# A change to a kernel

A Trainium2 kernel in raw Bass. Each change is traced through the code before it is run; then its result is given, and at the end why.

## The inputs

From the reference program:

~~~python
D_MODEL = 1024
BATCH = 1
SEQ = 128
DEPTH = 2
DEC_BATCH = 1
DEC_SEQ = 512
PAST_LEN = 256
GRID_W = 64
MLA_HEADS = D_MODEL // 128
MLA_NOPE = 64
MLA_ROPE = 32
MLA_V = 64
MLA_Q_RANK = 384
MLA_KV_RANK = 256
ROPE_BASE = 10000.0
Q_BLOCK = 128
HG_HEADS = D_MODEL // 256
HG_DK = 64
HG_DV = 64
HG_CHUNK = 16
HG_Z_CLIP = 60.0
MASK_NEG = -1e30
RW_HEADS = D_MODEL // 256
RW_HD = 64
RW_W_RANK = 64
RW_A_RANK = 64
RW_G_RANK = 128
RW_GN_EPS = 64e-5
N_EXPERTS = 16
EXPERT_FF = 1024
EC_FACTOR = 2
MLA_WIDTH = MLA_HEADS * MLA_V
HG_KW = HG_HEADS * HG_DK
HG_WIDTH = HG_HEADS * HG_DV
RW_WIDTH = RW_HEADS * RW_HD
MIX_WIDTH = MLA_WIDTH + HG_WIDTH + RW_WIDTH
MLA_COLS = MLA_Q_RANK + MLA_KV_RANK + MLA_ROPE
HG_COLS = 3 * HG_KW + 2 * HG_WIDTH
RW_COLS = 3 * RW_WIDTH + 2 * RW_W_RANK + 2 * RW_A_RANK + RW_G_RANK
IN_COLS = MLA_COLS + HG_COLS + RW_COLS
DEEPNORM_ALPHA = (2 * DEPTH) ** 0.25
DEEPNORM_BETA = (8 * DEPTH) ** -0.25
LN_EPS = 1e-5
RMS_EPS = 1e-6
~~~

The reference program's inputs, by name, type and shape:

~~~text
x_prompt: float32 [1, 128, 1024]
x_sample: float32 [1, 512, 1024]
cache_ckv: float32 [1, 2, 256, 256]
cache_krope: float32 [1, 2, 256, 32]
state_hgrn: float32 [1, 2, 2, 4, 64, 64]
state_rwkv: float32 [1, 2, 2, 4, 64, 64]
c: float32 [1, 1024]
c_ctx: float32 [1024]
ada_w: float32 [2, 1024, 6144]
ada_b: float32 [2, 6144]
w_in: float32 [2, 1024, 3104]
mla_q_norm: float32 [2, 384]
mla_w_uq: float32 [2, 384, 768]
mla_kv_norm: float32 [2, 256]
mla_w_ukv: float32 [2, 256, 1024]
hg_lb_logits: float32 [2, 2, 256]
hg_norm: float32 [2, 256]
rw_mu: float32 [2, 2, 1152]
rw_w0: float32 [2, 2, 256]
rw_w2: float32 [2, 2, 64, 256]
rw_a0: float32 [2, 2, 256]
rw_a2: float32 [2, 2, 64, 256]
rw_g2: float32 [2, 128, 256]
rw_k_k: float32 [2, 256]
rw_k_a: float32 [2, 256]
rw_r_k: float32 [2, 256]
rw_gn_w: float32 [2, 256]
rw_gn_b: float32 [2, 256]
w_out: float32 [2, 1024, 1024]
ln_g: float32 [2, 2, 1024]
ln_b: float32 [2, 2, 1024]
router: float32 [2, 1024, 16]
ex_w1: float32 [2, 16, 1024, 1024]
ex_w3: float32 [2, 16, 1024, 1024]
ex_w2: float32 [2, 16, 1024, 1024]
~~~

## The kernel

This version passes the check below. Parts that the changes do not touch are left out, as marked.

~~~python
from contextlib import ExitStack
import numpy as np
import concourse.bass as bass
from concourse import mybir
F32 = mybir.dt.float32
U32 = mybir.dt.uint32
ALU = mybir.AluOpType
ACT = mybir.ActivationFunctionType
AX = mybir.AxisListType.X
P = 128
DEPTH, DM, NPR, NSM = 2, 1024, 128, 512
NTOK = NPR + NSM
TILES = NTOK // P
KD = DM // P
PAST = 256
GRID_W = 64
NH, NOPE, ROPE, DV = 8, 64, 32, 64
QK = NOPE + ROPE
QR, KVR = 384, 256
MLA_COLS = QR + KVR + ROPE
HH, HD = 4, 64
HG0 = MLA_COLS
RW0 = HG0 + 5 * HH * HD
NRW = 9
NE, FF = 16, 1024
CAPS, CAPP = 2 * NSM // NE, 2 * NPR // NE
CAP = CAPS + CAPP
WIDE = 96
ORDER = (((0, CAPS, 0, 1), (CAPS, CAP, CAPS, 0)), ((0, CAPS, WIDE - CAPS, 1), (CAPS, CAP, 0, 0)))
C = 64
NCH = NTOK // C
LV = 7
ALPHA = float((2 * DEPTH) ** 0.25)
SCALE = float(QK) ** -0.5
PAD = NTOK + 3
TOKC = MLA_COLS + 2 * HH * HD
HGT = 6
# ... lines 38 to 40 left out
def constants():
# ... lines 42 to 50 left out
    hgm = m.transpose(2, 0, 1, 3).reshape(P, 2 * (LV + 1) * P)
    rwm = np.zeros((P, 2, P), np.float32)
    a, b = np.arange(C)[:, None], np.arange(C)[None, :]
    for d in range(2):
        strict, incl = ((a < b), (a <= b)) if d == 0 else ((a > b), (a >= b))
# ... lines 56 to 65 stand in the diff
    inv = (np.float32(10000.0) ** (-np.arange(quarter, dtype=np.float32) / np.float32(quarter))).astype(np.float32)
    ang = pos[:, :, None] * inv
    rope = np.zeros((QK, 2, NSM), np.float32)
    rope[:NOPE, 0] = 1.0
    rot = np.zeros((QK, ROPE), np.float32)
    for ax in range(2):
        for half in range(2):
            for q in range(quarter):
# ... lines 74 to 77 left out
                rot[NOPE + o, c] = 1.0 if half else -1.0
    reset = np.ones((P, 2, NTOK), np.float32)
    reset[:, 0, 0::C] = 0
    reset[:, 1, C - 1::C] = 0
# ... lines 82 to 88 stand in the diff
PC = {}
_n = 0
for _name, _w in (("qn", 3), ("mu0", 9), ("mu1", 9), ("w0", 4), ("a0", 4), ("kk", 2), ("ka", 2), ("rk", 2)):
    PC[_name] = _n
# ... lines 93 to 130 left out
class Chain:
    def __init__(self, eng, sem, at=0):
        self.eng, self.sem, self.n = eng, sem, at
    def add(self, ins):
        self.n += 1
        ins.then_inc(self.sem, 1)
        return self.n
    def join(self):
        self.eng.wait_ge(self.sem, self.n)
    def link(self, ins):
        self.add(ins)
        self.join()
def program(nc, d, o, taps=(), depth=DEPTH, stop=99):
    ctx = ExitStack()
    used = []
    with ctx:
        def sb(name, shape, dt=F32):
            return ctx.enter_context(nc.sbuf_tensor(name, shape, dt))
        def sem(name):
            s = ctx.enter_context(nc.semaphore(name))
            used.append(s)
            return s
        x = sb("x_sb", [P, TILES, DM])
# ... lines 154 to 160 stand in the diff
        reset = sb("reset_sb", [P, 2, NTOK])
        scT = sb("scT", [P, KD, 2])
        lball = sb("lball", [P, DEPTH, 4])
        lb = sb("lb_sb", [P, 4])
        oml = sb("oml", [P, 4])
# ... lines 166 to 169 left out
        arena = sb("arena", [P, 40600])
        ps = ctx.enter_context(nc.psum_tensor("ps", [P, 8, 512], F32))
        mod_d = nc.dram_tensor("mod_d", (2, 6, KD, P), F32, kind="Internal").ap()
        h2_d = nc.dram_tensor("h2_d", (NTOK, DM), F32, kind="Internal").ap()
        def part(at, *shape, rows=P, dt=F32):
            n = int(np.prod(shape))
            v = arena[0:rows, at:at + n]
            if dt != F32:
                v = v.bitcast(dt)
            if len(shape) > 1:
                names = "abcdef"[:len(shape)]
                v = v.rearrange(f"p ({' '.join(names)}) -> p {' '.join(names)}", **dict(zip(names, shape)))
            return v, at + n
        hT, a0 = part(0, KD, NTOK)
        mixT = hT
        hgT, a1 = part(a0, HGT, NTOK)
        rwT, a2 = part(a1, NRW, PAD)
# ... lines 187 to 194 left out
        S = {n: sem(n) for n in ("ld_const", "tap", "st_y")}
        S.update({n: ctx.enter_context(nc.semaphore(n)) for n in ("ld_x0", "ld_x1")})
        with nc.Block() as block:
            cv, z = part(0, KD, 2)
            lg, z = part(z, DEPTH, 4)
            tmp, z = part(z, 8, 4)
            @block.sync
            def _(sp):
                for dst, src in ((ident, "ident"), (blk, "blk"), (rot, "rot")):
# ... lines 204 to 210 stand in the diff
                sp.dma_start(lg.rearrange("p a b -> p (a b)"), d["lb"]).then_inc(S["ld_const"], 16)
                sp.dma_start(x[:, :, :], d["x"].rearrange("(t p) n -> p t n", p=P)).then_inc(S["ld_const"], 16)
                sp.wait_ge(S["ld_const"], 16 * 11)
            @block.scalar
            def _(act):
                a = chain("act", act)
                act.wait_ge(S["ld_const"], 176)
# ... lines 218 to 222 left out
            def _(dve):
                v = chain("dve", dve)
                dve.wait_ge(S["ld_const"], 176)
# ... lines 226 to 242 left out
        def clear_all():
# ... lines 244 to 247 left out
                    for s in used:
                        sp.sem_clear(s)
            nc.all_engine_barrier()
            for k in count:
# ... lines 252 to 258 stand in the diff
        e.a1, e.a2, e.FREE, e.chains, e.count, e.chain = a1, a2, FREE, chains, count, chain
        e.done = done
        clear_all()
        with nc.Fori(0, depth) as l:
# ... lines 263 to 296 left out
def phase_modulation(e):
    nc, d, l, S = e.nc, e.d, e.l, e.S
# ... lines 299 to 304 left out
    ps = e.ps
    with nc.Block() as block:
        @block.sync
        def _(sp):
            e.clear_last(sp)
            sp.dma_start(brow, d["ada_b"][l].rearrange("(o n) -> o n", o=1).to_broadcast([2, 6 * DM])).then_inc(S["ld_adab"], 16)
# ... lines 311 to 316 left out
            sp.dma_start(e.prow[:, :, :].rearrange("p a b -> p (a b)"),
                         d["prow"][l].rearrange("(o n) -> o n", o=1).to_broadcast([P, 1024])).then_inc(S["ld_par"], 16)
# ... lines 319 to 354 left out
def phase_project(e):
    nc, d, l, S, ps = e.nc, e.d, e.l, e.S, e.ps
# ... lines 357 to 364 left out
    with nc.Block() as block:
# ... lines 366 to 399 left out
        def place(n):
            kind, a, b = groups[n]
            if kind == "T":
                c0, c1 = (NPR, NTOK) if b else (0, NPR)
                dst = e.hgT[:, a, c0:c1] if a < HGT else e.rwT[:, a - HGT, pad_at(c0):pad_at(c0) + c1 - c0]
            else:
                c0, c1 = spans[b]
                dst = e.tok[:, a, c0:c1]
            return dst, ps[:, n % 8, 0:c1 - c0]
        @block.scalar
        def _(act):
            for n in range(0, len(groups), 2):
# ... lines 412 to 419 left out
                else:
                    dst, src = place(n)
# ... lines 422 to 424 left out
        def _(dve):
# ... lines 426 to 428 left out
            for n in range(1, len(groups), 2):
# ... lines 430 to 437 left out
                else:
                    dst, src = place(n)
# ... lines 440 to 447 left out
def phase_attention(e):
    nc, d, o, l, S, ps, tok = e.nc, e.d, e.o, e.l, e.S, e.ps, e.tok
# ... lines 450 to 468 left out
    units = [(h, t) for h in range(NH) for t in range(TILES)]
# ... lines 470 to 474 left out
    with nc.Block() as block:
# ... lines 476 to 510 left out
        def _(pe):
# ... lines 512 to 519 left out
            for t in range(KT):
                if t < TILES:
                    pe.wait_ge(S["kv_norm"], t + 1)
                    src = tok[:, t, QR:MLA_COLS]
                else:
                    src = cache[:, t - TILES, :]
# ... lines 526 to 600 left out
        def _(act):
# ... lines 602 to 608 left out
            for t in range(TILES):
                act.wait_ge(S["tq_ps"], t + 1)
                for k in range(3):
                    m = nc.scalar.activation(cqT[:, k, t * P:(t + 1) * P], ps[:, 2 * (t % 4), k * P:(k + 1) * P], ACT.Copy,
                                             scale=e.pcol[:, PC["qn"] + k:PC["qn"] + k + 1])
# ... lines 614 to 656 left out
        def _(dve):
# ... lines 658 to 702 left out
            for i, (h, t) in enumerate(units):
# ... lines 704 to 713 left out
                src = ps[:, 4:6, :].rearrange("p a b -> p (a b)")
# ... lines 715 to 721 left out
def phase_hgrn(e):
    nc, d, o, l, S, ps, tok = e.nc, e.d, e.o, e.l, e.S, e.ps, e.tok
# ... lines 724 to 728 left out
    for _ in range(2):
# ... lines 730 to 735 left out
    Sfin, z = e.part(z, 2, 2, HD)
# ... lines 737 to 741 left out
    units = [(0, 0), (0, 1), (1, 0), (4, 1), (2, 0), (3, 1), (3, 0), (2, 1), (4, 0), (1, 1)]
# ... lines 743 to 745 left out
        t, dr = units[u]
# ... lines 747 to 774 left out
    with nc.Block() as block:
# ... lines 776 to 828 left out
        def _(pe):
# ... lines 830 to 844 left out
            def out(i):
# ... lines 846 to 850 left out
                dst = ps[:, 4 + h % 2, hp * HD:(hp + 1) * HD]
# ... lines 852 to 895 left out
        def _(dve):
# ... lines 897 to 920 left out
            def collect(u):
# ... lines 922 to 926 left out
                for b in range(2):
                    src = ps[:, 4 + b, 0:2 * HD].rearrange("p (a v) -> p a v", a=2)
                    dst = oS[:, t, :].rearrange("p (a b v) -> p a b v", a=2, b=2)[:, :, b, :]
                    if seen:
                        nc.vector.tensor_tensor(dst, dst, src, ALU.add).then_inc(S["ou_sb"], 1)
                    else:
                        nc.vector.tensor_copy(dst, src).then_inc(S["ou_sb"], 1)
# ... lines 934 to 936 left out
            for u, (t, dr) in enumerate(units):
                nxt = run_levels(u + 1) if dr == 1 and u + 1 < U else None
                for h in range(HH):
# ... lines 940 to 943 left out
                    nc.vector.tensor_tensor(am[:, i % 2, :], ps[:, 2 * (i % 2):2 * (i % 2) + 2, :].rearrange("p a b -> p (a b)"),
                                            e.hgm[:, dr, :], ALU.mult).then_inc(S["at_sb"], 1)
                    if h == 0 and u:
                        collect(u - 1)
                    if h == 2 and (t, dr) not in last:
# ... lines 949 to 956 left out
                        src = ps[:, 7, 0:2 * HD].rearrange("p (a b) -> p a b", a=2)
                        if t == 0:
# ... lines 959 to 961 left out
                            dve.sem_inc(S["hg_state"], 1)
# ... lines 963 to 982 left out
            dve.sem_inc(S["hg_o"], 1)
# ... lines 984 to 990 left out
            v.link(nc.vector.reciprocal(ssq, ssq))
            nc.vector.tensor_tensor(ov, ov, ssq.rearrange("p (n o) -> p n o", o=1).to_broadcast([P, TILES * HH, HD]), ALU.mult
                                    ).then_inc(S["hg_on"], 1)
            e.done("dve", v)
# ... lines 995 to 1003 stand in the diff
    R = slice(0, NTOK)
    HI, LO = slice(C, P), slice(0, C)
    kk, z = e.part(e.a0, 2, NTOK)
    T, z = e.part(z, 3, NTOK)
    assert z <= e.a1
    KB, z = e.part(e.a1, 4, NCH, 2, C)
    assert z <= e.a2
# ... lines 1011 to 1034 stand in the diff
    wwa, z = e.part(z, 2, HH * HD)
    g2, z = e.part(z, HH * HD)
# ... lines 1037 to 1045 stand in the diff
        return pc[:, PC[name] + i:PC[name] + i + 1]
    def ck(c):
        return slice(C * c, C * c + C)
    def by_chunk(a):
        return a.rearrange("p (c t) -> p c t", t=C)
    lora = [(w, dr, pair, i) for w in range(2) for dr in range(2) for pair in range(2) for i in range(2)]
    with nc.Block() as block:
        @block.sync
        def _(sp):
            e.clear_last(sp)
            sp.dma_start(wwa, d["w_wa"][l]).then_inc(S["ld_rw"], 16)
            sp.dma_start(g2, d["w_g2"][l]).then_inc(S["ld_rw"], 16)
            sp.dma_start(S0, d["s_rw"][l].rearrange("d a p v -> p (d a) v")).then_inc(S["ld_rw"], 16)
            sp.wait_ge(S["rw_fin"], 1)
# ... lines 1060 to 1066 stand in the diff
            a = e.chain("act", act)
            act.wait_ge(S["rw_om"], 1)
            for c in range(NRW):
                for c0, c1 in cut:
# ... lines 1071 to 1078 left out
            for n, (w, dr, pair, i) in enumerate(lora):
                act.wait_ge(S["lo_ps"], n + 1)
                c0, c1 = cut[i]
                dst = by_chunk(AR[:, 2 * dr + pair, 0, c0:c1]) if w == 0 else KB[:, 2 * dr + pair, c0 // C:c1 // C, 1, :]
# ... lines 1083 to 1092 left out
            for dp in range(4):
                act.wait_ge(S["rw_E"], dp + 1)
                nc.scalar.activation(T[:, 2, R], T[:, 0, R], ACT.Exp, scale=-1.0).then_inc(S["rw_ex"], 1)
                nc.scalar.activation(AR[:, dp, 1, R], T[:, 0, R], ACT.Exp).then_inc(S["rw_ex"], 1)
                nc.scalar.activation(AR[:, dp, 0, R], AR[:, dp, 0, R], ACT.Exp).then_inc(S["rw_ex"], 1)
# ... lines 1098 to 1117 stand in the diff
            nc.scalar.activation(rs, rs, ACT.Sqrt, bias=e.eps[LO, 2:3], scale=1.0 / HD).then_inc(S["gn_rt"], 1)
            for k in range(2):
                act.wait_ge(S["ro_ps"], k + 1)
                nc.scalar.activation(e.mixT[:, 6 + k, :], ps[:, 2 * k:2 * k + 2, :].rearrange("p a b -> p (a b)")[:, 0:NTOK],
                                     ACT.Copy).then_inc(S["ro_ev"], 1)
            e.done("act", a)
        @block.gpsimd
        def _(pool):
            c = e.chain("pool", pool)
            for dp in range(4):
# ... lines 1128 to 1134 left out
                if dr == 0:
                    c.link(nc.gpsimd.tensor_copy(by_chunk(F[:, 6 + p, R]), KB[:, dp, :, 0, :]))
                else:
                    c.link(nc.gpsimd.tensor_tensor(by_chunk(F[:, 6 + p, R]), by_chunk(F[:, 6 + p, R]), KB[:, dp, :, 0, :], ALU.add))
                nc.gpsimd.tensor_tensor(KB[:, dp, :, 1, :], KB[:, dp, :, 1, :], by_chunk(kk[:, p, R]), ALU.mult).then_inc(S["rw_kd"], 1)
                pool.wait_ge(S["rw_kd"], dp + 1)
# ... lines 1141 to 1155 stand in the diff
        @block.tensor
        def _(pe):
            pe.wait_ge(S["ld_rw"], 48)
            pe.wait_ge(S["rw_th"], 1)
# ... lines 1160 to 1174 left out
                m.then_inc(S["vt_ps"], 1)
            for p in range(2):
                pe.wait_ge(S["rw_ksq"], p + 1)
                for i, (c0, c1) in enumerate(cut):
# ... lines 1179 to 1262 stand in the diff
                                         start=True, stop=True)
            m.then_inc(S["bo_ps"], 1)
            for c in range(NCH):
                m = nc.tensor.matmul(ps[LO, c // 2, (c % 2) * 256:(c % 2 + 1) * 256], F[:, 8, ck(c)], g2, start=True, stop=True)
            m.then_inc(S["ga_ps"], 1)
            pe.wait_ge(S["rw_out"], 1)
            for k in range(2):
# ... lines 1270 to 1272 left out
                m.then_inc(S["ro_ps"], 1)
        @block.vector
        def _(dve):
# ... lines 1276 to 1292 left out
            dve.sem_inc(S["rw_feat"], 1)
# ... lines 1294 to 1310 left out
            for dp in range(4):
# ... lines 1312 to 1314 left out
                if dp:
                    dve.wait_ge(S["rw_ex"], 3 * dp)
# ... lines 1317 to 1326 left out
                nc.vector.tensor_tensor(lw, T[:, 0, R], lw, ALU.subtract).then_inc(S["rw_E"], 1)
                dve.wait_ge(S["rw_E"], dp + 1)
                dve.wait_ge(S["rw_kd"], dp + 1)
                dve.wait_ge(S["rw_ex"], 3 * dp + 1)
                for w in range(2):
                    v.add(nc.vector.tensor_tensor(KB[:, dp, :, w, :], KB[:, dp, :, w, :], by_chunk(T[:, 2, R]), ALU.mult))
                dve.wait_ge(S["rw_ex"], 3 * dp + 2)
                v.add(nc.vector.tensor_tensor(AR[:, dp, 1, R], AR[:, dp, 1, R], F[:, p, R], ALU.mult))
                dve.wait_ge(S["rw_ex"], 3 * dp + 3)
                m = nc.vector.tensor_tensor(lw, lw, kk[:, p, R], ALU.mult)
                v.link(m)
                dve.sem_inc(S["rw_pre"], 1)
            v.link(nc.vector.tensor_tensor(G, end, mid, ALU.subtract))
            for dst, src, rows in ((slice(0, 1), slice(1, 2), (0, 2)), (slice(2, NCH - 1), slice(3, NCH), (0, 2)),
                                   (slice(1, 2), slice(0, 1), (2, 4)), (slice(3, NCH), slice(2, NCH - 1), (2, 4))):
# ... lines 1342 to 1423 stand in the diff
            v.link(nc.vector.reduce_sum(mu, yv, AX))
            v.link(nc.vector.tensor_scalar(mu, mu, 1.0 / HD, None, ALU.mult))
            v.link(nc.vector.tensor_tensor(yv, yv, col3(mu), ALU.subtract))
            dve.sem_inc(S["gn_c"], 1)
            dve.wait_ge(S["gn_sq"], 1)
            v.link(nc.vector.reduce_sum(rs, sq.rearrange("p (n v) -> p n v", v=HD), AX))
            dve.sem_inc(S["gn_var"], 1)
            dve.wait_ge(S["gn_rt"], 1)
# ... lines 1432 to 1435 left out
            dve.wait_ge(S["bo_ps"], 1)
# ... lines 1437 to 1440 left out
            dve.wait_ge(S["ga_ps"], 1)
            v.link(nc.vector.tensor_tensor(ys.rearrange("p c v -> p (c v)"), ys.rearrange("p c v -> p (c v)"),
                                           ps[LO, 0:5, :].rearrange("p a b -> p (a b)"), ALU.mult))
            dve.sem_inc(S["rw_out"], 1)
            e.done("dve", v)
def norm_steps(e, pre, src, brow, gb, y, st, src_ready, src_sem):
    nc, S, x = e.nc, e.S, e.x
    def vector(dve, v):
        dve.wait_ge(S[pre + "ld"], 32)
        for t in range(TILES):
# ... lines 1451 to 1459 left out
            if src_sem:
                dve.sem_inc(S[src_sem], 1)
# ... lines 1462 to 1466 left out
            dve.sem_inc(S[pre + "var"], 1)
# ... lines 1468 to 1470 left out
            dve.sem_inc(S[pre + "nm"], 1)
# ... lines 1472 to 1484 left out
    def loads(sp, which):
        d, l = e.d, e.l
        for g in range(2):
            sp.dma_start(brow[:, g, :], e.mod_d[g, 2 + 3 * which].rearrange("k p -> (k p)").rearrange("(o n) -> o n", o=1)
                         .to_broadcast([P, DM])).then_inc(S[pre + "ldg"], 16)
# ... lines 1490 to 1498 left out
    nc, d, l, S, ps = e.nc, e.d, e.l, e.S, e.ps
# ... lines 1500 to 1571 left out
    nc, d, l, S, ps = e.nc, e.d, e.l, e.S, e.ps
# ... lines 1573 to 1681 left out
def phase_experts(e):
    nc, d, l, S, ps = e.nc, e.d, e.l, e.S, e.ps
# ... lines 1684 to 1690 left out
    rows = (hA[:, :, 0:CAP], hB)
# ... lines 1692 to 1826 left out
            def add(i):
                for k, (t, h) in enumerate(blocks):
                    dve.wait_ge(S["sp_ps"], i * 10 + (k + 1))
                    nc.vector.tensor_tensor(yacc[:, t, h * 512:(h + 1) * 512], yacc[:, t, h * 512:(h + 1) * 512], ps[:, 6 + h, :],
                                            ALU.add).then_inc(S["sc_ev"], 1)
# ... lines 1832 to 1855 left out
    nc, S = e.nc, e.S
# ... lines 1857 to 1901 left out
~~~

## The check

Each version is built for the chip and then run in the instruction-level simulator with its race detector on. The run must end, and the outputs must be finite and agree with the reference within bounds. A version can fail by a data race, a semaphore race, a deadlock, NaN or inf, wrong values, a read of memory that it has not written, or a refusal by the build. The simulator fills memory that was never written with NaN and refuses most reads of bytes that still belong to an earlier tile.

## Change 1, to the kernel above

~~~diff
--- before.py
+++ after.py
@@ -56,10 +56,7 @@
         for r in range(2):
             rwm[r * C:(r + 1) * C, d, :C] = strict
             rwm[r * C:(r + 1) * C, d, C:] = incl
-    rwl = np.zeros((P, 2, 6, C), np.float32)
-    for d in range(2):
-        for j in range(6):
-            rwl[C:, d, j] = m[d, j + 1, :C, :C]
+    bds = m[:, 1:7].sum(1).transpose(2, 0, 1)
     blk = (s // C == t // C).astype(np.float32)
     quarter = ROPE // 4
     pos = np.stack([np.arange(NSM) // GRID_W, np.arange(NSM) % GRID_W], -1).astype(np.float32)
@@ -82,7 +79,7 @@
     iota = np.broadcast_to(np.arange(NTOK, dtype=np.float32), (P, NTOK))
     base = np.broadcast_to(np.where(np.arange(CAP) < CAPS, NPR, 0).astype(np.float32), (NE, CAP))
     return {
-        "ident": np.eye(P, dtype=np.float32), "hgm": hgm, "rwm": rwm.reshape(P, -1), "rwl": rwl.reshape(P, -1),
+        "ident": np.eye(P, dtype=np.float32), "hgm": hgm, "rwm": rwm.reshape(P, -1), "bds": bds.reshape(P, -1),
         "blk": blk, "rope": rope.reshape(QK, -1), "rot": rot, "reset": reset.reshape(P, -1), "iota": iota,
         "base": base,
     }
@@ -154,7 +151,7 @@
         ident = sb("ident_sb", [P, P])
         hgm = sb("hgm_sb", [P, 2, (LV + 1) * P])
         rwm = sb("rwm_sb", [P, 2, P])
-        rwl = sb("rwl_sb", [P, 2, 6, C])
+        bds = sb("bds_sb", [P, 2, P])
         blk = sb("blk_sb", [P, P])
         rope = sb("rope_sb", [QK, 2, NSM])
         rot = sb("rot_sb", [QK, ROPE])
@@ -204,7 +201,7 @@
                     sp.dma_start(dst[:, :], d[src]).then_inc(S["ld_const"], 16)
                 sp.dma_start(hgm[:, :, :].rearrange("p a b -> p (a b)"), d["hgm"]).then_inc(S["ld_const"], 16)
                 sp.dma_start(rwm[:, :, :].rearrange("p a b -> p (a b)"), d["rwm"]).then_inc(S["ld_const"], 16)
-                sp.dma_start(rwl[:, :, :, :].rearrange("p a b c -> p (a b c)"), d["rwl"]).then_inc(S["ld_const"], 16)
+                sp.dma_start(bds[:, :, :].rearrange("p a b -> p (a b)"), d["bds"]).then_inc(S["ld_const"], 16)
                 sp.dma_start(rope[:, :, :].rearrange("p a b -> p (a b)"), d["rope"]).then_inc(S["ld_const"], 16)
                 sp.dma_start(reset[:, :, :].rearrange("p a b -> p (a b)"), d["reset"]).then_inc(S["ld_const"], 16)
                 sp.dma_start(cv, d["cvec"]).then_inc(S["ld_const"], 16)
@@ -252,7 +249,7 @@
                 count[k] = 0
         e = Shared()
         e.nc, e.d, e.o, e.x, e.ident, e.hgm = nc, d, o, x, ident, hgm
-        e.rwm, e.rwl, e.blk, e.rope, e.rot, e.reset = rwm, rwl, blk, rope, rot, reset
+        e.rwm, e.bds, e.blk, e.rope, e.rot, e.reset = rwm, bds, blk, rope, rot, reset
         e.scT, e.lball, e.lb, e.oml, e.modc, e.pcol = scT, lball, lb, oml, modc, pcol
         e.prow, e.eps, e.ps, e.mod_d, e.h2_d, e.part = prow, eps, ps, mod_d, h2_d, part
         e.hT, e.mixT, e.hgT, e.rwT, e.tok, e.a0 = hT, mixT, hgT, rwT, tok, a0
@@ -995,9 +992,9 @@
 RWKV_SEMS = (
     "ld_rw", "rw_om", "rw_f0", "rw_feat", "rw_th", "rw_k0", "rw_ksq", "lo_ps", "lo_ev", "vt_ps", "vt_ev", "kn_ps",
     "rw_kmax", "rw_krt", "rw_kn", "rw_kd", "rw_bon", "rw_E", "rw_ex", "rw_pre", "rw_G0", "rw_G", "m_ps", "l_ps",
-    "kb_ps", "kb_sb", "mj", "x_new", "t1_ps", "t1_sb", "dy_ps", "dx_ps", "y_fin", "sm", "vz", "rh_ps", "rh_sb",
-    "u_ps", "u_sb", "rs_ps", "rs_ev", "y_ps", "y_ev", "rw_sfin", "fin_ps", "rw_fin", "st_rw", "gn_c", "gn_sq",
-    "gn_var", "gn_rt", "bo_ps", "ga_ps", "rw_out", "ro_ps", "ro_ev",
+    "kb_ps", "kb_sb", "mj", "t1_ps", "t1_sb", "sm", "vz", "rh_ps", "rh_sb", "u_ps", "u_sb", "rs_ps", "y_ps", "y_ev",
+    "rw_sfin", "fin_ps", "rw_fin", "st_rw", "gn_c", "gn_sq", "gn_var", "gn_rt", "bo_ps", "ga_ps", "rw_out", "ro_ps",
+    "ro_ev", "dxy_ps", "ls", "m_sb", "mt_ps", "mt_sb", "xy", "xy1",
 )
 def phase_rwkv(e):
     nc, d, o, l, S, ps = e.nc, e.d, e.o, e.l, e.S, e.ps
@@ -1011,24 +1008,30 @@
     F, z = e.part(e.a2, NRW, NTOK)
     AR, z = e.part(z, 4, 2, NTOK)
     Vc, z = e.part(z, NCH, HH * HD, rows=C)
-    ys, z = e.part(z, NCH, HH * HD, rows=C)
     VU, z = e.part(z, 2, 8, HD)
-    KBt, z = e.part(z, 2, 2, P)
-    M, z = e.part(z, 8, P)
-    Mj, z = e.part(z, 5, 8, C)
-    sq = Mj[LO].rearrange("p a b c -> p (a b c)")
-    X, z = e.part(z, 8, C)
-    Y, z = e.part(z, 8, C)
-    T1, z = e.part(z, 8, C)
-    RH, z = e.part(z, 8, C)
-    Sm, z = e.part(z, 4, HD)
-    Sn, z = e.part(z, 4, HD)
+    KBt, z = e.part(z, 2, 4, P)
+    RH, z = e.part(z, HH, HD)
+    Sm, z = e.part(z, 4, 2, HD)
+    Sn, z = e.part(z, 4, 2, HD)
     S0, z = e.part(z, 4, HD)
-    Sfin, z = e.part(z, 4, HD)
-    So, z = e.part(z, 2, 2, P, rows=C)
+    S0b, z = e.part(z, 4, 2, HD)
+    Sfin, z = e.part(z, 4, 2, HD)
+    yst0 = z
+    Yst, z = e.part(z, 2, TILES, HH, P)
+    sq, _ = e.part(yst0, NCH * HH * HD, rows=C)
+    Ms, z1 = e.part(e.a0, 2, HH, P)
+    Mj, z1 = e.part(z1, 2, 2, HH, P)
+    assert z1 <= e.a1
+    M, z1 = e.part(e.a0, 2, 8, P)
+    So, z1 = e.part(z1, 4, P)
+    assert z1 <= e.a1
+    X, z1 = e.part(e.a2, 2, HH, P)
+    T1, z1 = e.part(z1, 2, HH, P)
+    ys, _ = e.part(e.a2, NCH, HH * HD, rows=C)
     mid, z = e.part(z, 4, NCH)
     end, z = e.part(z, 4, NCH)
     G, z = e.part(z, 4, NCH)
+    Gb, z = e.part(z, 4, NCH, 2)
     om, z = e.part(z, NRW)
     mu, z = e.part(z, NCH * HH, rows=C)
     rs, z = e.part(z, NCH * HH, rows=C)
@@ -1037,9 +1040,11 @@
     assert z <= 40600, z
     cut = ((NPR, NTOK), (0, NPR))
     DECAY = -float(np.exp(-0.5))
-    units = [(par, dr, pair) for par in range(2) for dr in range(2) for pair in range(2)]
     steps = [(0, 1), (1, 0)] + [(2 + i, NCH - 1 - i) for i in range(NCH - 2)]
     NS = len(steps)
+    LVC = 5
+    def blockrow(c):
+        return slice(C * (c % 2), C * (c % 2) + C)
     first = (True, False) + (True,) * 4 + (False,) * 4
     pc = e.pcol
     def col(name, i):
@@ -1060,7 +1065,7 @@
             for dr in range(2):
                 for par in range(2):
                     sp.dma_start(o["n_rw"][0, l, dr].rearrange("(a b) v k -> b v a k", a=2)[par],
-                                 So[:, dr, :, par * HD:(par + 1) * HD]).then_inc(S["st_rw"], 16)
+                                 So[par * HD:(par + 1) * HD, 2 * dr:2 * dr + 2, par * HD:(par + 1) * HD]).then_inc(S["st_rw"], 16)
             sp.wait_ge(S["st_rw"], 64)
         @block.scalar
         def _(act):
@@ -1098,20 +1103,30 @@
             act.wait_ge(S["rw_G0"], 1)
             a.link(nc.scalar.activation(G, G, ACT.Exp))
             nc.scalar.activation(mid, mid, ACT.Exp).then_inc(S["rw_G"], 1)
-            for s in range(NS):
-                act.wait_ge(S["kb_ps"], s + 1)
-                if s:
-                    act.wait_ge(S["rs_ps"], s)
-                nc.scalar.activation(KBt, ps[:, 4, :].rearrange("p (a b c) -> p a b c", a=2, b=2), ACT.Copy).then_inc(S["kb_sb"], 1)
-                for j in range(5):
-                    n = 5 * s + j
-                    act.wait_ge(S["t1_ps"], n + 1)
-                    nc.scalar.activation(T1[HI], ps[HI, 5, :].rearrange("p (a b) -> p a b", a=8), ACT.Copy).then_inc(S["t1_sb"], 1)
-                act.wait_ge(S["u_ps"], s + 1)
-                nc.scalar.activation(VU[HI, s % 2], ps[HI, 5, :].rearrange("p (a b) -> p a b", a=8), ACT.Copy, scale=-1.0
-                                     ).then_inc(S["u_sb"], 1)
+            for t in range(TILES):
+                for ln in range(2):
+                    act.wait_ge(S["mt_ps"], 2 * t + ln + 1)
+                    if t:
+                        act.wait_ge(S["mj"], 2 * LVC * t)
+                    nc.scalar.activation(Ms[:, ln], ps[:, 6 + ln, :].rearrange("p (a b) -> p a b", a=HH), ACT.Copy
+                                         ).then_inc(S["mt_sb"], 1)
+                for j in range(LVC):
+                    for ln in range(2):
+                        act.wait_ge(S["t1_ps"], (LVC * t + j) * 2 + ln + 1)
+                        nc.scalar.activation(T1[:, ln], ps[:, 4 + ln, :].rearrange("p (a b) -> p a b", a=HH), ACT.Copy
+                                             ).then_inc(S["t1_sb"], 1)
+            for s in range(-1, NS):
+                if s >= 0:
+                    for dr in range(2):
+                        act.wait_ge(S["u_ps"], 2 * s + dr + 1)
+                        nc.scalar.activation(VU[HI, s % 2, 4 * dr:4 * dr + 4], ps[HI, 5 + dr, 0:4 * HD].rearrange("p (a b) -> p a b", a=4),
+                                             ACT.Copy, scale=-1.0).then_inc(S["u_sb"], 1)
+                if s + 1 < NS:
+                    act.wait_ge(S["kb_ps"], s + 2)
+                    nc.scalar.activation(KBt[:, (s + 1) % 2], ps[:, 4, :].rearrange("p (a b) -> p a b", a=4), ACT.Copy
+                                         ).then_inc(S["kb_sb"], 1)
             act.wait_ge(S["fin_ps"], 1)
-            nc.scalar.activation(So.rearrange("p a b c -> p (a b c)"), ps[LO, 6, :], ACT.Copy).then_inc(S["rw_fin"], 1)
+            nc.scalar.activation(So.rearrange("p a b -> p (a b)"), ps[:, 6, :], ACT.Copy).then_inc(S["rw_fin"], 1)
             act.wait_ge(S["gn_c"], 1)
             nc.scalar.activation(sq, ys.rearrange("p a b -> p (a b)"), ACT.Square).then_inc(S["gn_sq"], 1)
             act.wait_ge(S["gn_var"], 1)
@@ -1141,15 +1156,35 @@
             for p in range(2):
                 c.link(nc.gpsimd.tensor_tensor(F[:, 6 + p, R], F[:, 6 + p, R], F[:, p, R], ALU.mult))
                 nc.gpsimd.tensor_scalar(F[:, 6 + p, R], F[:, 6 + p, R], col("rk", p), None, ALU.mult).then_inc(S["rw_bon"], 1)
+            pool.wait_ge(S["rw_pre"], 4)
+            def masked(dst, src, dr, j):
+                return nc.gpsimd.tensor_tensor(dst, src, e.hgm[:, dr, (j + 1) * P:(j + 2) * P].rearrange("p (o n) -> p o n", o=1)
+                                               .to_broadcast([P, HH, P]), ALU.mult)
+            def next_mask(t, j, ln):
+                k = LVC * t + j
+                if k >= 2:
+                    pool.wait_ge(S["t1_ps"], 2 * (k - 2) + ln + 1)
+                masked(Mj[:, ln, k % 2], Ms[:, ln], ln, j + 1).then_inc(S["mj"], 1)
+            idn = e.ident[:, :].rearrange("p (o n) -> p o n", o=1).to_broadcast([P, HH, P])
+            for t in range(TILES):
+                for ln in range(2):
+                    pool.wait_ge(S["mt_sb"], 2 * t + ln + 1)
+                    c.add(masked(X[:, ln], T1[:, ln], 1 - ln, 0))
+                    c.link(masked(Yst[:, ln, t], Ms[:, ln], ln, 0))
+                    c.add(nc.gpsimd.tensor_tensor(X[:, ln], idn, X[:, ln], ALU.subtract))
+                    c.link(nc.gpsimd.tensor_tensor(Yst[:, ln, t], idn, Yst[:, ln, t], ALU.subtract))
+                    pool.sem_inc(S["xy1"], 1)
+                    next_mask(t, 0, ln)
+                for j in range(1, LVC):
+                    for ln in range(2):
+                        next_mask(t, j, ln)
             pool.wait_ge(S["vt_ev"], NCH // 2)
             for s, chunks in enumerate(steps):
                 if s >= 2:
-                    pool.wait_ge(S["y_ps"], 2 * (s - 1))
+                    pool.wait_ge(S["y_ps"], s - 1)
                 for dr in range(2):
-                    for par in range(2):
-                        c.add(nc.gpsimd.tensor_copy(
-                            VU[LO, s % 2, 4 * par + 2 * dr:4 * par + 2 * dr + 2, :],
-                            Vc[:, chunks[dr], :].rearrange("p (a b v) -> p a b v", a=2, b=2)[:, :, par, :]))
+                    c.add(nc.gpsimd.tensor_copy(VU[LO, s % 2, 4 * dr:4 * dr + 4, :],
+                                                Vc[:, chunks[dr], :].rearrange("p (a v) -> p a v", a=4)))
                 c.join()
                 nc.gpsimd.memset(VU[HI, s % 2], 0.0).then_inc(S["vz"], 1)
             e.done("pool", c)
@@ -1179,84 +1214,103 @@
                     m = nc.tensor.matmul(ps[:, 4 + 2 * p + i, 0:c1 - c0], e.blk[:, :], T[:, p, c0:c1], start=True, stop=True)
                     m.then_inc(S["kn_ps"], 1)
             pe.wait_ge(S["rw_pre"], 4)
+            for t in range(TILES):
+                for ln in range(2):
+                    if t:
+                        pe.wait_ge(S["xy"], 2 * (LVC * t - 1) + ln + 1)
+                    for par in range(2):
+                        for pair in range(2):
+                            r, dp = slice(HD * par, HD * par + HD), 2 * ln + pair
+                            m = nc.tensor.matmul(ps[:, 2 * ln + par, pair * P:(pair + 1) * P], AR[r, dp, 0, t * P:(t + 1) * P],
+                                                 KB[r, dp, 2 * t:2 * t + 2, 1, :], start=True, stop=True)
+                        m.then_inc(S["l_ps"], 1)
+                for ln in range(2):
+                    pe.wait_ge(S["ls"], 2 * t + ln + 1)
+                    for h in range(HH):
+                        m = nc.tensor.transpose(ps[:, 6 + ln, h * P:(h + 1) * P], T1[:, ln, h, :], e.ident[:, :])
+                    m.then_inc(S["mt_ps"], 1)
+                for j in range(LVC):
+                    for ln in range(2):
+                        n = (LVC * t + j) * 2 + ln
+                        if j == 0:
+                            pe.wait_ge(S["xy1"], 2 * t + ln + 1)
+                        else:
+                            pe.wait_ge(S["xy"], n - 1)
+                        pe.wait_ge(S["mj"], n + 1)
+                        for h in range(HH):
+                            m = nc.tensor.matmul(ps[:, 4 + ln, h * P:(h + 1) * P], Mj[:, ln, (LVC * t + j) % 2, h, :], X[:, ln, h, :],
+                                                 start=True, stop=True)
+                        m.then_inc(S["t1_ps"], 1)
+                    for ln in range(2):
+                        pe.wait_ge(S["t1_sb"], (LVC * t + j) * 2 + ln + 1)
+                        if j < LVC - 1:
+                            for h in range(HH):
+                                nc.tensor.matmul(ps[:, 2 * ln, h * P:(h + 1) * P], Yst[:, ln, t, h, :], T1[:, ln, h, :],
+                                                 start=True, stop=True)
+                        for h in range(HH):
+                            m = nc.tensor.matmul(ps[:, 2 * ln + 1, h * P:(h + 1) * P], T1[:, ln, h, :], Yst[:, ln, t, h, :],
+                                                 start=True, stop=True)
+                        m.then_inc(S["dxy_ps"], 1)
             pe.wait_ge(S["rw_G"], 1)
+            pe.wait_ge(S["xy"], 2 * LVC * TILES)
+            def matrices(s):
+                chunks = steps[s]
+                if s:
+                    pe.wait_ge(S["m_sb"], 4 * s)
+                    pe.wait_ge(S["kb_sb"], s)
+                for par in range(2):
+                    for dp in range(4):
+                        r, c = slice(HD * par, HD * par + HD), chunks[dp // 2]
+                        m = nc.tensor.matmul(ps[:, par, dp * P:(dp + 1) * P], KB[r, dp, c].rearrange("p a b -> p (a b)"),
+                                             AR[r, dp, :, ck(c)], start=True, stop=True)
+                    m.then_inc(S["m_ps"], 1)
+                for dp in range(4):
+                    m = nc.tensor.transpose(ps[:, 4, dp * P:(dp + 1) * P], KB[:, dp, chunks[dp // 2]].rearrange("p a b -> p (a b)"),
+                                            e.ident[:, :])
+                m.then_inc(S["kb_ps"], 1)
+            def with_state(dst, dp, c, w, s):
+                nc.tensor.matmul(dst, AR[:, dp, w, ck(c)], Sm[:, dp].rearrange("p a b -> p (a b)"), start=True, stop=False,
+                                 skip_group_check=True)
+                for par in range(2):
+                    u = 2 * dp + par
+                    m = nc.tensor.matmul(dst[:, par * HD:(par + 1) * HD], M[:, s % 2, u, w * C:(w + 1) * C], VU[:, s % 2, u, :],
+                                         start=False, stop=True, skip_group_check=True)
+                return m
+            matrices(0)
             for s, chunks in enumerate(steps):
+                pe.wait_ge(S["sm"], s + 1)
+                pe.wait_ge(S["vz"], s + 1)
+                pe.wait_ge(S["m_sb"], 4 * s + 4)
+                for dp in range(4):
+                    c = chunks[dp // 2]
+                    m = with_state(ps[blockrow(c), 2, (dp % 2) * P:(dp % 2 + 1) * P], dp, c, 0, s)
+                m.then_inc(S["rh_ps"], 1)
+                pe.wait_ge(S["rh_sb"], s + 1)
                 if s:
                     pe.wait_ge(S["y_ev"], s)
-                    pe.wait_ge(S["rh_sb"], s)
-                for u, (par, dr, pair) in enumerate(units):
-                    r, cc, dp = slice(HD * par, HD * par + HD), ck(chunks[dr]), 2 * dr + pair
-                    m = nc.tensor.matmul(ps[:, par, (u % 4) * P:(u % 4 + 1) * P], KB[r, dp, chunks[dr]].rearrange("p a b -> p (a b)"), AR[r, dp, :, cc],
-                                         start=True, stop=True)
-                    if u == 3:
-                        m.then_inc(S["m_ps"], 1)
-                m.then_inc(S["m_ps"], 1)
-                for u, (par, dr, pair) in enumerate(units):
-                    r, cc, dp = slice(HD * par, HD * par + HD), ck(chunks[dr]), 2 * dr + pair
-                    m = nc.tensor.matmul(ps[HI, 2 + par, (u % 4) * C:(u % 4 + 1) * C], AR[r, dp, 0, cc], KB[r, dp, chunks[dr], 1, :],
-                                         start=True, stop=True)
-                    if u == 3:
-                        m.then_inc(S["l_ps"], 1)
-                m.then_inc(S["l_ps"], 1)
-                if s:
-                    pe.wait_ge(S["rs_ev"], s)
+                for dr in range(2):
+                    c = chunks[dr]
+                    for h in range(HH):
+                        m = nc.tensor.matmul(ps[HI, 5 + dr, h * HD:(h + 1) * HD], Yst[blockrow(c), dr, c // 2, h, blockrow(c)],
+                                             RH[blockrow(c), h, :], start=True, stop=True)
+                    m.then_inc(S["u_ps"], 1)
+                if s + 1 < NS:
+                    matrices(s + 1)
+                pe.wait_ge(S["u_sb"], 2 * s + 2)
+                pe.wait_ge(S["kb_sb"], s + 1)
                 for dp in range(4):
-                    m = nc.tensor.transpose(ps[:, 4, dp * P:(dp + 1) * P], KB[:, dp, chunks[dp // 2]].rearrange("p a b -> p (a b)"), e.ident[:, :])
-                m.then_inc(S["kb_ps"], 1)
-                for j in range(5):
-                    n = 5 * s + j
-                    pe.wait_ge(S["x_new"], n + 1)
-                    pe.wait_ge(S["mj"], n + 1)
-                    if s and j == 0:
-                        pe.wait_ge(S["u_sb"], s)
-                    for u in range(8):
-                        m = nc.tensor.matmul(ps[HI, 5, u * C:(u + 1) * C], Mj[HI, j, u, :], X[HI, u, :], start=True, stop=True)
-                    m.then_inc(S["t1_ps"], 1)
-                    pe.wait_ge(S["t1_sb"], n + 1)
-                    for u in range(8):
-                        m = nc.tensor.matmul(ps[HI, 7, u * C:(u + 1) * C], T1[HI, u, :], Y[HI, u, :], start=True, stop=True)
-                    m.then_inc(S["dy_ps"], 1)
-                    if j < 4:
-                        for u in range(8):
-                            m = nc.tensor.matmul(ps[HI, 6, u * C:(u + 1) * C], Y[HI, u, :], T1[HI, u, :], start=True, stop=True)
-                        m.then_inc(S["dx_ps"], 1)
-                pe.wait_ge(S["sm"], s + 1)
-                pe.wait_ge(S["vz"], s + 1)
-                pe.wait_ge(S["y_fin"], s + 1)
-                for u, (par, dr, pair) in enumerate(units):
-                    r, cc, dp = slice(HD * par, HD * par + HD), ck(chunks[dr]), 2 * dr + pair
-                    dst = ps[HI, 2 + par, (u % 4) * C:(u % 4 + 1) * C]
-                    nc.tensor.matmul(dst, AR[r, dp, 0, cc], Sm[r, dp, :], start=True, stop=False)
-                    m = nc.tensor.matmul(dst, M[:, u, 0:C], VU[:, s % 2, u, :], start=False, stop=True)
-                    if u == 3:
-                        m.then_inc(S["rh_ps"], 1)
-                m.then_inc(S["rh_ps"], 1)
-                pe.wait_ge(S["rh_sb"], s + 1)
-                for u in range(8):
-                    m = nc.tensor.matmul(ps[HI, 5, u * C:(u + 1) * C], Y[HI, u, :], RH[HI, u, :], start=True, stop=True)
-                m.then_inc(S["u_ps"], 1)
-                pe.wait_ge(S["u_sb"], s + 1)
-                pe.wait_ge(S["kb_sb"], s + 1)
-                for u, (par, dr, pair) in enumerate(units):
-                    dp = 2 * dr + pair
-                    m = nc.tensor.matmul(ps[HD * par:HD * par + HD, 4, dp * HD:(dp + 1) * HD], KBt[:, dr, pair, par * HD:(par + 1) * HD],
-                                         VU[:, s % 2, u, :], start=True, stop=True)
+                    m = nc.tensor.matmul(ps[:, 7, dp * P:(dp + 1) * P], KBt[:, s % 2, dp, :],
+                                         VU[:, s % 2, 2 * dp:2 * dp + 2, :].rearrange("p a b -> p (a b)"), start=True, stop=True)
                 m.then_inc(S["rs_ps"], 1)
-                for u, (par, dr, pair) in enumerate(units):
-                    r, cc, dp = slice(HD * par, HD * par + HD), ck(chunks[dr]), 2 * dr + pair
-                    dst = ps[LO, par, (u % 4) * C:(u % 4 + 1) * C]
-                    nc.tensor.matmul(dst, AR[r, dp, 1, cc], Sm[r, dp, :], start=True, stop=False)
-                    m = nc.tensor.matmul(dst, M[:, u, C:P], VU[:, s % 2, u, :], start=False, stop=True)
-                    if u == 3:
-                        m.then_inc(S["y_ps"], 1)
+                for dp in range(4):
+                    m = with_state(ps[LO, 5, dp * P:(dp + 1) * P], dp, chunks[dp // 2], 1, s)
                 m.then_inc(S["y_ps"], 1)
             pe.wait_ge(S["rw_sfin"], 1)
             for dp in range(4):
-                m = nc.tensor.transpose(ps[LO, 6, dp * P:(dp + 1) * P], Sfin[:, dp, :], e.ident[:, :])
+                m = nc.tensor.transpose(ps[:, 6, dp * P:(dp + 1) * P], Sfin[:, dp].rearrange("p a b -> p (a b)"), e.ident[:, :])
             m.then_inc(S["fin_ps"], 1)
             pe.wait_ge(S["rw_bon"], 2)
             pe.wait_ge(S["y_ev"], NS)
-            pe.wait_ge(S["rs_ev"], NS)
             for c in range(NCH):
                 for p in range(2):
                     m = nc.tensor.matmul(ps[LO, 7, c * HH + 2 * p:c * HH + 2 * p + 2], F[:, 6 + p, ck(c)], e.blk[:, 0:P:C],
@@ -1342,82 +1396,73 @@
                 q = slice(*rows)
                 v.link(nc.vector.tensor_tensor(G[:, q, dst], G[:, q, dst], mid[:, q, src], ALU.add))
             dve.sem_inc(S["rw_G0"], 1)
-            v.link(nc.vector.memset(Sm, 0.0))
+            v.add(nc.vector.memset(Sm, 0.0))
+            v.add(nc.vector.memset(S0b, 0.0))
+            v.link(nc.vector.memset(Gb, 0.0))
             dve.wait_ge(S["rw_G"], 1)
             dve.wait_ge(S["ld_rw"], 48)
-            for dr, c in ((0, 2), (1, NCH - 1)):
-                v.link(nc.vector.tensor_tensor(S0[:, 2 * dr:2 * dr + 2, :], S0[:, 2 * dr:2 * dr + 2, :],
-                                               mid[:, 2 * dr:2 * dr + 2, c:c + 1].to_broadcast([P, 2, HD]), ALU.mult))
+            for par, r in enumerate((LO, HI)):
+                v.add(nc.vector.tensor_copy(Gb[r, :, :, par:par + 1], G[r].rearrange("p a (c o) -> p a c o", o=1)))
+                for dr, c in ((0, 2), (1, NCH - 1)):
+                    v.add(nc.vector.tensor_tensor(S0b[r, 2 * dr:2 * dr + 2, par, :], S0[r, 2 * dr:2 * dr + 2, :],
+                                                  mid[r, 2 * dr:2 * dr + 2, c:c + 1].to_broadcast([C, 2, HD]), ALU.mult))
+            v.join()
             dve.sem_inc(S["sm"], 1)
-            for s, chunks in enumerate(steps):
+            dve.wait_ge(S["rw_bon"], 2)
+            for t in range(TILES):
+                for ln in range(2):
+                    strict = e.bds[:, ln:ln + 1, :].to_broadcast([P, 2, P])
+                    for par in range(2):
+                        dve.wait_ge(S["l_ps"], 4 * t + 2 * ln + par + 1)
+                        dst = T1[:, ln].rearrange("p (a b) c -> p a b c", a=2)[:, :, par, :]
+                        v.add(nc.vector.tensor_tensor(dst, ps[:, 2 * ln + par, 0:2 * P].rearrange("p (a b) -> p a b", a=2), strict,
+                                                      ALU.mult))
+                    v.join()
+                    dve.sem_inc(S["ls"], 1)
+                for j in range(LVC):
+                    for ln in range(2):
+                        dve.wait_ge(S["dxy_ps"], (LVC * t + j) * 2 + ln + 1)
+                        if j < LVC - 1:
+                            v.add(nc.vector.tensor_tensor(X[:, ln], X[:, ln], ps[:, 2 * ln, :].rearrange("p (a b) -> p a b", a=HH),
+                                                          ALU.subtract))
+                        v.link(nc.vector.tensor_tensor(Yst[:, ln, t], Yst[:, ln, t],
+                                                       ps[:, 2 * ln + 1, :].rearrange("p (a b) -> p a b", a=HH), ALU.subtract))
+                        dve.sem_inc(S["xy"], 1)
+            def mask(s):
                 for par in range(2):
                     dve.wait_ge(S["m_ps"], 2 * s + par + 1)
-                    m = nc.vector.tensor_tensor(M[:, 4 * par:4 * par + 4, :].rearrange("p (a b) c -> p a b c", a=2),
-                                                ps[:, par, :].rearrange("p (a b c) -> p a b c", a=2, b=2),
-                                                e.rwm[:, :, :].rearrange("p a (o c) -> p a o c", o=1).to_broadcast([P, 2, 2, P]), ALU.mult)
-                    v.add(m)
-                v.join()
-                Mv = M[HI, :, 0:C]
-                def level(dr, j):
-                    return e.rwl[HI, dr, j:j + 1, :].to_broadcast([C, 2, C])
-                for j in range(5):
-                    for par in range(2):
-                        for dr in range(2):
-                            us = slice(4 * par + 2 * dr, 4 * par + 2 * dr + 2)
-                            m = nc.vector.tensor_tensor(Mj[HI, j, us, :], M[HI, us, 0:C], level(dr, j + 1), ALU.mult)
-                            v.add(m)
-                    v.join()
-                    dve.sem_inc(S["mj"], 1)
-                    if j == 0:
-                        for par in range(2):
-                            for dr in range(2):
-                                us = slice(4 * par + 2 * dr, 4 * par + 2 * dr + 2)
-                                dve.wait_ge(S["l_ps"], 2 * s + par + 1)
-                                lp = ps[HI, 2 + par, 2 * dr * C:(2 * dr + 2) * C].rearrange("p (a b) -> p a b", a=2)
-                                v.add(nc.vector.tensor_tensor(X[HI, us, :], lp, level(1 - dr, 0), ALU.mult))
-                                v.add(nc.vector.tensor_tensor(Y[HI, us, :], M[HI, us, 0:C], level(dr, 0), ALU.mult))
-                        v.join()
-                        idn = e.ident[HI, C:P].rearrange("p (o c) -> p o c", o=1).to_broadcast([C, 8, C])
-                        v.link(nc.vector.tensor_tensor(X[HI], idn, X[HI], ALU.subtract))
-                        v.link(nc.vector.tensor_tensor(Y[HI], idn, Y[HI], ALU.subtract))
-                        dve.sem_inc(S["x_new"], 1)
-                for j in range(5):
-                    n = 5 * s + j
-                    dve.wait_ge(S["dy_ps"], n + 1)
-                    if j < 4:
-                        dve.wait_ge(S["dx_ps"], 4 * s + j + 1)
-                        v.add(nc.vector.tensor_tensor(X[HI], X[HI], ps[HI, 6, :].rearrange("p (a b) -> p a b", a=8), ALU.subtract))
-                    v.link(nc.vector.tensor_tensor(Y[HI], Y[HI], ps[HI, 7, :].rearrange("p (a b) -> p a b", a=8), ALU.subtract))
-                    dve.sem_inc(S["x_new" if j < 4 else "y_fin"], 1)
-                for par in range(2):
-                    dve.wait_ge(S["rh_ps"], 2 * s + par + 1)
-                    v.add(nc.vector.tensor_copy(RH[HI, 4 * par:4 * par + 4, :], ps[HI, 2 + par, 0:4 * C].rearrange("p (a b) -> p a b", a=4)))
-                v.join()
-                dve.sem_inc(S["rh_sb"], 1)
+                    Mv = M[:, s % 2].rearrange("p (d a b) c -> p d a b c", d=2, a=2)
+                    for dr in range(2):
+                        nc.vector.tensor_tensor(Mv[:, dr, :, par, :], ps[:, par, dr * 2 * P:(dr + 1) * 2 * P].rearrange("p (a c) -> p a c", a=2),
+                                                e.rwm[:, dr:dr + 1, :].to_broadcast([P, 2, P]), ALU.mult).then_inc(S["m_sb"], 1)
+            mask(0)
+            for s, chunks in enumerate(steps):
+                dve.wait_ge(S["rh_ps"], s + 1)
+                nc.vector.tensor_copy(RH, ps[:, 2, 0:4 * HD].rearrange("p (a b) -> p a b", a=4)).then_inc(S["rh_sb"], 1)
+                if s + 1 < NS:
+                    mask(s + 1)
                 dve.wait_ge(S["rs_ps"], s + 1)
-                v.link(nc.vector.tensor_tensor(Sn, Sm, ps[:, 4, 0:4 * HD].rearrange("p (a b) -> p a b", a=4), ALU.add))
-                dve.sem_inc(S["rs_ev"], 1)
-                for par in range(2):
-                    dve.wait_ge(S["y_ps"], 2 * s + par + 1)
-                    for dr in range(2):
-                        dst = ys[:, chunks[dr], :].rearrange("p (a b v) -> p a b v", a=2, b=2)[:, :, par, :]
-                        src = ps[LO, par, 2 * dr * C:(2 * dr + 2) * C].rearrange("p (a b) -> p a b", a=2)
-                        if first[s]:
-                            v.add(nc.vector.tensor_copy(dst, src))
-                        else:
-                            v.add(nc.vector.tensor_tensor(dst, dst, src, ALU.add))
-                v.join()
-                dve.sem_inc(S["y_ev"], 1)
+                v.link(nc.vector.tensor_tensor(Sn, Sm, ps[:, 7, :].rearrange("p (a b c) -> p a b c", a=4, b=2), ALU.add))
+                dve.wait_ge(S["y_ps"], s + 1)
                 to = Sfin if s == 1 else Sm
                 for dr in range(2):
                     q = slice(2 * dr, 2 * dr + 2)
-                    v.add(nc.vector.tensor_tensor(to[:, q, :], Sn[:, q, :], G[:, q, chunks[dr]:chunks[dr] + 1].to_broadcast([P, 2, HD]),
-                                                  ALU.mult))
+                    v.add(nc.vector.tensor_tensor(to[:, q], Sn[:, q], Gb[:, q, chunks[dr], :].rearrange("p a (b o) -> p a b o", o=1)
+                                                  .to_broadcast([P, 2, 2, HD]), ALU.mult))
                 v.join()
                 if s == 1:
-                    v.link(nc.vector.tensor_copy(Sm, S0))
+                    v.link(nc.vector.tensor_copy(Sm, S0b))
                     dve.sem_inc(S["rw_sfin"], 1)
                 dve.sem_inc(S["sm"], 1)
+                for dr in range(2):
+                    dst = ys[:, chunks[dr], :]
+                    src = ps[LO, 5, dr * 4 * HD:(dr + 1) * 4 * HD]
+                    if first[s]:
+                        v.add(nc.vector.tensor_copy(dst, src))
+                    else:
+                        v.add(nc.vector.tensor_tensor(dst, dst, src, ALU.add))
+                v.join()
+                dve.sem_inc(S["y_ev"], 1)
             yv = ys.rearrange("p c (h v) -> p (c h) v", v=HD)
             col3 = lambda a: a.rearrange("p (n o) -> p n o", o=1).to_broadcast([C, NCH * HH, HD])
             row3 = lambda i: e.prow[LO, i:i + 1, :].to_broadcast([C, NCH, HH * HD])
~~~

### Trace

1. Hunks in order.
 - Constants: `rwl` becomes `bds`, [128,2,128]; the load count stays 11.
 - `RWKV_SEMS`: five names leave, seven come (`dxy_ps`, `ls`, `m_sb`, `mt_ps`, `mt_sb`, `xy`, `xy1`).
 - Arena: `Ms`, `Mj`, `M`, `So` overlay `kk`/`T`; `X`, `T1`, `ys` overlay `F`; `sq` overlays `Yst`; states become block diagonal.
 - Sync: `So` slice of the store.
 - Scalar: `Ms`, `T1`, `VU`, `KBt`, `So` evictions.
 - Pool: masks, X/Y starts, `VU`.
 - Tensor: inversion per 128-token tile, then the ten steps, all eight banks.
 - Vector: masks, updates, state, `ys`.

2. Space. a0 = 5120, a1 = 8960, a2 = 8960 + 9*643 = 14747. F ends 20507, AR 25627, Vc 28187, VU 29211, KBt 30235, RH 30491, Sm/Sn 31515, S0 31771, S0b 32283, Sfin 32795, Yst 37915, mid/end/G 38035, Gb 38115, om/mu/rs 38204, wwa 38716, g2 38972. That leaves 1628 floats (6512 bytes) under 40600. `Ms`+`Mj` take 3072 and `M`+`So` 2560 of the 3840 between a0 and a1.

3. Do the overlays land on live data? `X`/`T1` take F offsets 0–2047 and `ys` 0–2559, hence rows 0–3 (4*640 = 2560). Rows 6, 7 and 8, read late by `bo` and `ga`, start at 3840. Pool reads F[:,p] for the bonus; the vector queue has `dve.wait_ge(S["rw_bon"], 2)` before its first T1 write, and pool writes X after its own bonus. `kk`/`T` readers finish before `rw_pre` 4, since the vector queue waits `rw_kd` and `rw_ex` per dp; Ms follows through l_ps, ls, mt_ps. The hidden readers of F cannot be checked here.

4. Masks. `hgm` is `m.transpose(2, 0, 1, 3)`, so m is [d, level, s, t]. `bds` sums levels 1–6 and transposes to [t, d, s]. The matmul with AR as lhsT and KB as rhs gives L[t, s], so this orientation fits. Transposing the masked T1 gives M[s, t] for `Ms`. `masked(..., 0)` uses block 1, as `rwl` j=0 did; `next_mask` reaches j+1 = 5, block 6. X takes direction 1-ln, as before.

5. Inversion counts. For t=0, j=0: `mj` comes in order (ln0, ln1), pe wants n+1 = 1, 2. For j=1, ln=0: n=2, `xy` ≥ 1, the j=0 ln=0 update. For t=4, j=4, ln=1: n=49, `mj` ≥ 50, `xy` ≥ 48, which is j=3 ln=1. Total xy is 50 = 2*5*5, matching the later wait. At t=1 the L matmuls need `xy` ≥ 9 and 10, the last updates of t=0.

6. Could a buffer be overwritten early? `Mj` parity k%2 waits `t1_ps` of k-2. `Ms` for t waits `mj` ≥ 10t. T1 from DVE at t+1 follows l_ps, behind the dxy matmuls that read T1; pool's read of T1 is joined by `c.link` before `xy1`, which gates the ACT overwrite. The Trainium skill's tensor page states matmuls start and complete in program order, which makes `t1_ps` and `l_ps` cover earlier reads. No unordered pair remains.

7. Banks in the inversion. L: 2ln+par, one row tile per bank. mt: 6+ln; t1: 4+ln, held until `t1_sb`; dxy: 2ln and 2ln+1, after `ls` or the previous xy. While DVE reads banks 2, 3 for ln=1, pe may write 0, 1 only.

8. Does `rh` collide in bank 2? Rows come from `blockrow(c)`. Steps are (0,1), (1,0), (2,9), (3,8) … (9,2): parities always differ, so the directions occupy opposite halves, columns (dp%2)*128. The PSUM page says a first matmul clears written bits of its bank over the quadrants it writes. In `with_state` dp=0 finishes both accumulating matmuls before dp=1 starts, so a cleared group is already complete. y in bank 5, rows 0–63, behaves alike.

9. Row tiles in `u`: dr=0 into bank 5 and dr=1 into bank 6, upper half, each from one row tile. The y matmuls write bank 5 lower only after `u_sb` 2s+2; the next u waits `y_ev` s+1. So ACT, DVE and pe stay apart there.

10. Step pipeline. s=0: `matrices(0)` fills banks 0, 1, 4; ACT at s=-1 waits `kb_ps` 1. pe waits m_sb 4, produces rh, u, then `matrices(1)` needs m_sb 4 and kb_sb 1, both available. DVE `mask(1)` after rh_sb writes M[1]. s=5: M[(6)%2] was last read by y of s=4, and DVE waited `y_ps` 5. KBt[0] was last read by rs of s=4, before the transposes behind `kb_ps` 7. s=9: no further matrices, m_sb 40 in all. No circular wait: ACT takes u before the next KBt, and pe issues in that order.

11. Removed waits. `rs_ev` guarded the state product: bank 7 is read into Sn with `v.link`, before `sm`, which pe awaits for s+1; the final `bo` write in bank 7 sits behind `y_ev` NS. VU: pool waits `y_ps` s-1, so step s-2 is done; `vz` gates rh with zero upper rows, then ACT fills -U.

12. Does the full 128-wide state product pollute? Off-diagonal blocks of Sn are finite and multiplied by `Gb`, memset 0 there; `Sm` and `S0b` are memset too. At s=1 the result goes to Sfin, then Sm takes S0b. DVE overwrites Sm after `y_ps` s+1, the last reader. Cross-chunk L values use the same per-chunk factors as the in-chunk corners, so nothing grows past what was masked before.

13. Tail. Sfin transposed gives rows (par v), columns (par k); the store takes the diagonal blocks, [64,2,64]. Bank 6 is clear after u_sb 20. `sq` is written after `gn_c`, when all Yst reads are done. Head order h = 2*pair+par agrees in VU, M (u = 2dp+par), RH and ys. GpSimd operands are all in SBUF; no vector instruction has two PSUM inputs.

14. Every suspicion tested closes. The riskiest access is T1 over F rows 1–3, closed by the `rw_bon` wait plus `rw_pre`; next is bank 2, closed by the odd sums of the chunk pairs. Residual risk lies in unseen F readers and total semaphore count. The forecast is a pass.

Verdict before the run: it passes the check (chance of passing: 82 in 100).

### Result

The version passed the check.

## Why change 1 passed

A near version failed with a data race:

~~~text
RaceCondition: Single-core race (core 0)
WRITE(arena) without proper synchronization with prior op READ(arena) which is Pool instruction #195, but this WRITE is only synchronized with Pool instructions through #192.
Prior Instruction I-5217 :  PL TensorTensor out=[dt.float32@arena_set+19227:[[40600, 128], [1, 640]]] in=[dt.float32@arena_set+19227:[[40600, 128], [1, 640]], dt.float32@arena_set+15387:[[40600, 128], [1, 640]]] op=AluOpType.mult  update:S[pool_chain]++1
[cut]
~~~

From that version to this one:

~~~diff
--- before.py
+++ after.py
@@ -1409,4 +1409,5 @@
             v.join()
             dve.sem_inc(S["sm"], 1)
+            dve.wait_ge(S["rw_bon"], 2)
             for t in range(TILES):
                 for ln in range(2):
~~~

It holds because the overlay of `X` and `T1` on `F` waits for Pool's last reads of the overlaid rows. `T1` starts 1024 columns after `e.a2`, at arena column 15771. `F` row 1 covers columns 15387 to 16026, so `T1[:, 0]` overwrites its last 256.

The near version lacked only `dve.wait_ge(S["rw_bon"], 2)`. The message names Pool I-5217, a multiply with inputs at 19227 and 15387. These are `F` row 7 and row 1: the `p = 1` trip of `F[:, 6 + p, R], F[:, 6 + p, R], F[:, p, R]`. The writer is not named; it is likely the Vector engine's first masked write into `T1`. The matmuls behind `l_ps` wait for `rw_pre`, which implies Pool's `rw_kd` work but not its later bonus products; the message says the ordering reached only #192, against the read at #195.

With the line, `rw_bon` reaches 2 on the `p = 1` `tensor_scalar`, which follows the linked multiply, so the read has finished. The rule, that a write must be ordered after every earlier read of its bytes, comes from the message.

The trace in hindsight. The forecast was right. Step 3 decided it, quoting the `rw_bon` wait before the first `T1` write.

Step 7 is false: "pe may write 0, 1 only". While the Vector engine reads banks 2 and 3 for `ln = 1`, the tensor engine may already write the next `t1` for `ln = 0` into bank 4, since of the Vector engine's updates that waits only for the `ln = 0` one; banks 0 and 1 are written during the `ln = 1` update only at a tile boundary. The banks remain disjoint, so the finding stands.

Step 12's claim on cross-chunk magnitudes, and step 3's unseen `F` readers, rested on left-out lines; the pass shows only that neither did harm in the simulator for these inputs. On a chip: not run.

To carry over. When new scratch tiles are laid over a buffer that another engine still reads, list that engine's last reads of each overlaid row and find a wait that counts them; a semaphore raised by earlier work of the same engine does not cover later reads.
